# A change to a kernel

A Trainium2 kernel in raw Bass. Each change is traced through the code before it is run; then its result is given, and at the end why.

## The inputs

From the reference program:

~~~python
D_MODEL = 1024
BATCH = 1
SEQ = 1024
DEPTH = 2
CTX_LEN = 256
GRID_W = 64
F32 = jnp.float32
GLA_HEADS = 4
GLA_DK = 64
GLA_DV = 64
GLA_GATE_RANK = 16
GLA_GATE_NORM = 16.0
GLA_CHUNK = 64
DIFF_HEADS = 4
DIFF_DH = 32
DIFF_DV = 2 * DIFF_DH
SWA_HEADS = 8
SWA_KV_HEADS = 2
SWA_Q_PER_KV = SWA_HEADS // SWA_KV_HEADS
SWA_DH = 64
WINDOW = 128
BLOCK = 128
ROPE_BASE = 10000.0
GLA_QK_W = GLA_HEADS * GLA_DK
GLA_V_W = GLA_HEADS * GLA_DV
DIFF_QK_W = DIFF_HEADS * 2 * DIFF_DH
DIFF_V_W = DIFF_HEADS * DIFF_DV
SWA_Q_W = SWA_HEADS * SWA_DH
SWA_KV_W = SWA_KV_HEADS * SWA_DH
IN_SPLITS = (GLA_QK_W, GLA_QK_W, GLA_V_W, GLA_V_W, GLA_GATE_RANK, GLA_GATE_RANK,
             DIFF_QK_W, DIFF_QK_W, DIFF_V_W, SWA_Q_W, SWA_KV_W, SWA_KV_W)
IN_WIDTH = 2 * GLA_QK_W + 2 * GLA_V_W + 2 * GLA_GATE_RANK + 2 * DIFF_QK_W + DIFF_V_W + SWA_Q_W + 2 * SWA_KV_W
MIX_WIDTH = GLA_V_W + DIFF_V_W + SWA_Q_W
FFN_HIDDEN = ((8 * D_MODEL // 3 + 255) // 256) * 256
def setup_inputs(seed: int = 0) -> dict:
    key = jax.random.key(seed)
    ks = jax.random.split(key, 20)
    D = D_MODEL
    def nrm(k, shape, s):
        return jax.random.normal(k, shape, F32) * s
    return {
        'x': nrm(ks[0], (BATCH, SEQ, D), 1.0),
        'c': nrm(ks[1], (BATCH, D), 1.0),
        'ctx': nrm(ks[2], (BATCH, CTX_LEN, D), 1.0),
        'c_ctx': nrm(ks[3], (D,), 1.0),
        'w_ada': nrm(ks[4], (DEPTH, D, 6 * D), 0.5 * D ** -0.5),
        'b_ada': nrm(ks[5], (DEPTH, 6 * D), 0.02),
        'w_in': nrm(ks[6], (DEPTH, D, IN_WIDTH), D ** -0.5),
        'w_gla_gate': nrm(ks[7], (DEPTH, 2, GLA_GATE_RANK, GLA_QK_W), GLA_GATE_RANK ** -0.5),
        'b_gla_gate': nrm(ks[8], (DEPTH, 2, GLA_QK_W), 0.1),
        'gla_norm_g': 1.0 + nrm(ks[9], (DEPTH, GLA_DV), 0.02),
        'diff_lambda': nrm(ks[10], (DEPTH, 4, DIFF_DH), 0.1),
        'diff_norm_g': 1.0 + nrm(ks[11], (DEPTH, DIFF_DV), 0.02),
        'swa_sink': nrm(ks[12], (DEPTH, SWA_HEADS), 0.5),
        'w_out': nrm(ks[13], (DEPTH, MIX_WIDTH, D), MIX_WIDTH ** -0.5 * DN_BETA),
        'ln_g': 1.0 + nrm(ks[14], (DEPTH, 2, D), 0.02),
        'ln_b': nrm(ks[15], (DEPTH, 2, D), 0.02),
        'w_ffn_gate': nrm(ks[16], (DEPTH, D, FFN_HIDDEN), D ** -0.5),
        'w_ffn_up': nrm(ks[17], (DEPTH, D, FFN_HIDDEN), D ** -0.5),
        'w_ffn_down': nrm(ks[18], (DEPTH, FFN_HIDDEN, D), FFN_HIDDEN ** -0.5 * DN_BETA),
    }
def setup_inputs(seed=0):
    import zlib
    import numpy as np
    out = dict(_drawn_inputs(seed))
    spreads = {}
    factors = {'ctx': 5.035,
     'b_ada': 4.993,
     'w_gla_gate': 7.588,
     'b_gla_gate': 8.0,
     'gla_norm_g': 51.24,
     'diff_lambda': 8.0,
     'diff_norm_g': 44.266,
     'swa_sink': 200.0}
    for name, (base, spread) in spreads.items():
        noise = np.random.default_rng([zlib.crc32(name.encode()), seed]).standard_normal(out[name].shape)
        drawn = base * np.exp(spread * noise) if base else spread * noise
        out[name] = __import__('jax').numpy.asarray(drawn.astype(out[name].dtype))
    for name, factor in factors.items():
        out[name] = (out[name] * factor).astype(out[name].dtype)
    return out
~~~

## The kernel

This version passes the check below. Parts that the changes do not touch are left out, as marked.

~~~python
import math
from contextlib import ExitStack
import concourse.bass as bass
import concourse.mybir as mybir
F32 = mybir.dt.float32
F32R = mybir.dt.float32r
I32 = mybir.dt.int32
ALU = mybir.AluOpType
ACT = mybir.ActivationFunctionType
AX = mybir.AxisListType
P = 128
LAYERS = 2
D = 1024
KT = D // P
N_CTX, N_LAT = 256, 1024
T = N_CTX + N_LAT
CTX_TILES, LAT_TILES = N_CTX // P, N_LAT // P
TILES = CTX_TILES + LAT_TILES
BANK = 512
# ... lines 20 to 36 left out
NCH = T // CH
LEVELS = [64, 32, 16, 8, 4, 2, 1]
DIFF_HEADS, DIFF_DH = 4, 32
SWA_HEADS, SWA_Q_PER_KV, SWA_DH = 8, 4, 64
SWA_KEYS = N_CTX + 3 * P
# ... lines 42 to 56 left out
        self.r, self.units, self.before = r, units, before
# ... lines 58 to 76 left out
    def sem(name):
        return nc.alloc_semaphore(phase + name)
# ... lines 79 to 85 left out
        sb, ps, sem = allocators(nc, ctx, "ada_")
# ... lines 87 to 134 left out
def norm_tiles(nc, t, res, kind, layer, tiles, last):
    with nc.cleanup_on_exit(), ExitStack() as ctx:
        sb, ps, sem = allocators(nc, ctx, f"norm_{kind}{layer}_")
# ... lines 138 to 153 left out
        gate = sb(nm + "gate", [P, 2, D]) if post else None
# ... lines 155 to 157 left out
        scale = sb(nm + "scale", [P, 2, KT])
# ... lines 159 to 229 left out
        def _(sp):
# ... lines 231 to 235 left out
            def step(i, r, live):
# ... lines 237 to 242 left out
                if has_chunk(i, r - MUL, live, MUL):
                    u = r - MUL
                    l, cols = chunk(i, u)
                    bias = t["b_ada"][l:l + 1, cols].to_broadcast([2, BANK])
                    if not isinstance(i, int) or chunk_count(i, u) > 2:
                        wait_apart(sp, row_done, chunk_count(i, u) - 2, sp_passed)
                    sp.dma_start(aB[:, u % 2, :], bias).then_inc(bias_in[u % 2], 16)
# ... lines 250 to 307 left out
        def _(dve):
            if attn:
                for k in range(KT):
                    dve.wait_ge(wo_hi, k + 1)
                    dve.tensor_tensor(wolo[:, k, :], staging[k % NS], wohi[:, k, :].bitcast(F32), ALU.subtract).then_inc(wo_lo, 1)
            dve.wait_ge(const_in, const_loads)
            if modulated:
                dve.tensor_scalar(scale[:, streams[0]:2, :], scale[:, streams[0]:2, :], 1.0, None, ALU.add).then_inc(one_plus, 1)
# ... lines 316 to 327 left out
            def step(i, r, live):
                if post and live(SUM):
# ... lines 330 to 338 left out
                    dve.tensor_tensor(h[:, s, :], y, gate[:, stream(i, u), :], ALU.mult).then_inc(gated, 1)
# ... lines 340 to 372 left out
        def _(act):
# ... lines 374 to 381 left out
            def normalize(i, u, j, dst):
                s = u % 2
                act.wait_ge(mv_done[j], count(i, u))
                act.activation(sd[:, s, j:j + 1], mv[:, s, j, 1:2], ACT.Sqrt, bias=eps[:, 0:1]).then_inc(sd_done[j], 1)
# ... lines 386 to 388 left out
                act.activation(dst[:, s, :], h[:, s, :], ACT.Identity, scale=rstd[:, s, j:j + 1], bias=nmu[:, s, j:j + 1]).then_inc(normed[j], 1)
            def step(i, r, live):
# ... lines 391 to 395 left out
                if modulated and live(SPLIT):
                    u, s = r - SPLIT, (r - SPLIT) % 2
                    act.wait_ge(turned, count(i, u))
                    for k in range(KT):
                        m = act.activation(x[:, s, k * P:(k + 1) * P], TR[:, s, k, :], ACT.Identity,
                                           scale=scale[:, stream(i, u), k:k + 1], bias=shift[:, stream(i, u), k:k + 1])
# ... lines 402 to 408 left out
        def _(pool):
            pool.memset(eps[:, :], EPS).then_inc(eps_set, 1)
            for st in streams:
                if modulated:
                    for dst, at in ((shift, next_mod[1]), (scale, next_mod[2])):
                        pool.dma_start(dst[:, st, :], t["mod"][next_mod[0], 1 - st, at * D:(at + 1) * D].rearrange("(k p) -> p k", p=P)).then_inc(const_in, 16)
                if post:
                    pool.dma_start(gate[:, st, :], t["mod"][layer, 1 - st:2 - st, gate_at * D:(gate_at + 1) * D].to_broadcast([P, D])).then_inc(const_in, 16)
# ... lines 417 to 420 left out
            def step(i, r, live):
                if attn and live(0):
                    s = r % 2
                    pool.wait_ge(mix_hi, count(i, r))
                    pool.tensor_tensor(mlo[:, s, :, :], mix[:, 0, :, :], mhi[:, s, :, :].bitcast(F32), ALU.subtract).then_inc(mix_lo, 1)
# ... lines 426 to 429 left out
                if modulated and live(SPLIT):
# ... lines 431 to 433 left out
                    pool.tensor_tensor(ulo[:, :, at], x[:, s, :].rearrange("p (k n) -> p k n", k=KT), uhi[:, :, at].bitcast(F32), ALU.subtract).then_inc(u_lo, 1)
            stagger(pool, step)
def input_projection(nc, t, res, layer):
    with nc.cleanup_on_exit(), ExitStack() as ctx:
        sb, ps, sem = allocators(nc, ctx, f"in{layer}_")
# ... lines 439 to 484 left out
        def _(pool):
# ... lines 486 to 491 left out
            def split(n, i, s, first):
                pool.wait_ge(w_hi, n + 1)
                pool.tensor_tensor(wlo[:, s, :, :], raw[:, s, :].rearrange("p (k n) -> p k n", k=KT),
                                   whi[:, s, :, :].bitcast(F32), ALU.subtract).then_inc(w_ready, 1)
# ... lines 496 to 552 left out
        def _(dve):
            dve.wait_ge(rope_in, 32)
            def rope(n, i, s, table, first=False):
                m = n - PLAIN_TILES + 1
                x = stage[:, s, N_CTX:T]
                wait_apart(dve, evacuated, (n + 1) * NCHK, passed)
                dve.stream_shuffle(swap[:, s, :], x, MASK).then_inc(swapped, 1)
                dve.wait_ge(swapped, m)
                dve.tensor_tensor(x, x, cos[:, table, :], ALU.mult).then_inc(cos_done, 1)
                dve.tensor_tensor(swap[:, s, :], swap[:, s, :], sin[:, table, :], ALU.mult).then_inc(sin_done, 1)
                dve.wait_ge(cos_done, m)
                dve.wait_ge(sin_done, m)
                dve.tensor_tensor(x, x, swap[:, s, :], ALU.add).then_inc(roped, 1)
                dve.wait_ge(roped, m)
                if not first:
                    dve.wait_ge(stored_hl[s], (i - PLAIN_TILES // 2) * 32)
                dve.tensor_copy(shi[:, s, :], stage[:, s, :]).then_inc(out_hi, 1)
                dve.wait_ge(out_hi, m)
                dve.tensor_tensor(slo[:, s, :], stage[:, s, :], shi[:, s, :].bitcast(F32), ALU.subtract).then_inc(out_lo, 1)
            for s in range(2):
                rope(PLAIN_TILES + s, PLAIN_TILES // 2, s, 0, True)
            for lo, hi, table in ((T_DQ // 2 + 1, T_SQ // 2, 0), (T_SQ // 2, pairs, 1)):
                with dve.Fori(lo, hi) as i:
                    for s in range(2):
                        rope(i * 2 + s, i, s, table)
            rope(IN_TILES - 1, pairs, 0, 1)
def gated_linear_attention(nc, t, res, layer):
    with nc.cleanup_on_exit(), ExitStack() as ctx:
        sb, ps, sem = allocators(nc, ctx, f"gla{layer}_")
        nm = f"gla{layer}_"
        ident = res["ident"]
        H, STEPS, RING = 4, 5, 3
        NS = H * STEPS
        HALF = P // 2
        PAIRS = NCH // 2
        BACK = [1, 0] + list(range(NCH - 1, 1, -1))
        zs = sb(nm + "z", [P, T])
        wg = sb(nm + "wg", [P, 4, 2, HALF])
        lv = sb(nm + "levels", [P, 2 + len(LEVELS), P], F32R)
        ghi = sb(nm + "ghi", [P, NCH, 4 * P], F32R)
        glo = sb(nm + "glo", [P, NCH, 4 * P], F32R)
        kq = sb(nm + "kq", [P, 2, 2, T])
        E = sb(nm + "E", [P, 2, 2, T])
        X = sb(nm + "X", [P, RING, T])
        XAB = sb(nm + "XAB", [P, 2, 2, T])
        A = sb(nm + "A", [P, 2, NCH, P])
        V = sb(nm + "V", [P, NCH, 2 * P])
        KT_ = sb(nm + "KeT", [P, NCH, P])
        S = sb(nm + "S", [P, 2, NCH, HALF])
        dec = sb(nm + "dec", [P, 2, NCH])
        masks = sb(nm + "masks", [P, 10, HALF], I32)
        out = sb(nm + "out", [P, 2, T])
        go = sb(nm + "go", [P, 2, T])
        zero = sb(nm + "zero", [P, BANK], F32R)
        normg = sb(nm + "normg", [P, 1])
        block_mean = sb(nm + "block_mean", [P, P])
        eps = sb(nm + "eps", [P, 1])
        sd = sb(nm + "sd", [P, 2, 2 * NCH])
        rs = sb(nm + "rs", [P, 2, 2 * NCH])
        U = ps(nm + "unit", [P, 2, 3 * BANK])
        DP = ps(nm + "dist", [P, 2, BANK])
        load = {n: sem(f"gla_{n}_in") for n in ("z", "w", "lv", "v", "mask", "go", "g", "bm")}
        kq_in = [sem(f"kq_in{s}") for s in range(2)]
        tables, tables_set = 2 + len(LEVELS), sem("tables_set")
# ... lines 617 to 622 stand in the diff
        silu_done, gate_ready, squared, rs_done, og_done, stored = (
# ... lines 624 to 631 stand in the diff
            order.append(name)
            taker.append((engine, takes))
        for g in range(NS):
            h, p = divmod(g, STEPS)
            if p == 0:
                if h:
                    plan(("output", h - 1), "act", 1)
                plan(("keys", h), "act", 2)
                plan(("diagonal", h), "dve", 1)
            elif p == 1:
                plan(("level", h, 0), "act", 2)
                plan(("states", h), "dve", NCH - 1)
                plan(("level", h, 1), "act", 4)
            else:
                for l in range(2 * p - 2, min(2 * p, len(LEVELS))):
                    plan(("level", h, l), "dve", 2)
                if h == 2 and p == 3:
                    plan(("mean", 0), "act", 1)
                if h == 2 and p == 4:
                    plan(("root", 0), "dve", 1)
        for name, engine in ((("output", H - 1), "act"), (("mean", 1), "act"), (("root", 1), "dve")):
            plan(name, engine, 1)
        at = {name: n for n, name in enumerate(order)}
        def taken(name):
            engine = taker[at[name]][0]
            return sum(k for e, k in taker[:at[name] + 1] if e == engine)
        def left(name):
            return sum({"keys": 1, "level": 1, "diagonal": 1, "output": 4}.get(x[0], 0) for x in order[:at[name]])
        def made(name):
            return at[name] + 1
        pieces = [[range(4 * k, min(4 * k + 4, NCH)) for k in range(3)] if g % STEPS == 4 else [range(2 * k, 2 * k + 2) for k in range(PAIRS)]
                  for g in range(NS)]
        first_piece = [sum(len(x) for x in pieces[:g]) for g in range(NS + 1)]
        def levels_of(g):
            h, p = divmod(g, STEPS)
            return [] if p == 0 else list(range(2 * p - 2, min(2 * p, len(LEVELS))))
        def x_before(g):
            return sum(len(levels_of(j)) or 1 for j in range(g))
        def x_count(h, l):
            return x_before(h * STEPS + 1 + l // 2) + l % 2 + 1
        def ab_count(h):
            return x_before(h * STEPS) + 1
        def level_number(h, l):
            return h * len(LEVELS) + l
        def fslot(s, c):
            return U[:, s, c * HALF:(c + 1) * HALF]
        def bslot(s, c):
            return U[:, s, 3 * BANK - T // 2 + c * HALF:3 * BANK - T // 2 + (c + 1) * HALF]
        def chunk(c):
            return slice(c * P, (c + 1) * P)
        def halves(ap, m):
            return ap.rearrange("p (n h m) -> p n h m", h=2, m=m)
        UP, DOWN = slice(0, HALF), slice(HALF, P)
        @block.sync
        def _(sp):
            for base in (0, 64):
                sp.dma_start(zs[base:base + GATE_RANK, :], proj[T_Z * P:T_Z * P + GATE_RANK, 0:T]).then_inc(load["z"], 16)
                rows = slice(T_Z * P + GATE_RANK, T_Z * P + 2 * GATE_RANK)
                sp.dma_start(zs[base + GATE_RANK:base + 2 * GATE_RANK, 1:T], proj[rows, 0:T - 1]).then_inc(load["z"], 16)
                sp.dma_start(zs[base + GATE_RANK:base + 2 * GATE_RANK, 0:1], proj[rows, T - 1:T]).then_inc(load["z"], 16)
            sp.wait_ge(wg_zero, 1)
            for base in (0, 64):
                for d in range(2):
                    sp.dma_start(wg[base + d * GATE_RANK:base + (d + 1) * GATE_RANK, :, d, :],
                                 t["w_gate"][layer, d].rearrange("r (h k) -> r h k", h=H)).then_inc(load["w"], 16)
                    sp.dma_start(wg[base + 32:base + 33, :, d, :], t["b_gate"][layer, d:d + 1, :].rearrange("a (h k) -> a h k", h=H)).then_inc(load["w"], 16)
            sp.dma_start(out[:, :, :], proj[T_GV * P:(T_GV + 2) * P, 0:T].rearrange("(i p) n -> p i n", p=P)).then_inc(load["v"], 16)
            sp.dma_start(X[:, 2, 0:tables * P].rearrange("p (l n) -> p l n", n=P), t["gla_levels"]).then_inc(load["lv"], 16)
            def keys_and_queries(h):
                for rows, a, b in ((UP, T_GK, T_GQ), (DOWN, T_GQ, T_GK)):
                    for which, tile in ((0, a), (1, b)):
                        sp.dma_start(kq[rows, h % 2, which, :], proj[tile * P + h * HALF:tile * P + (h + 1) * HALF, 0:T]).then_inc(kq_in[h % 2], 16)
            keys_and_queries(0)
            keys_and_queries(1)
            sp.dma_start(go[:, :, :], proj[T_GO * P:(T_GO + 2) * P, 0:T].rearrange("(i p) n -> p i n", p=P)).then_inc(load["go"], 16)
            sp.dma_start(masks[:, :, :], t["gla_masks"]).then_inc(load["mask"], 16)
            sp.dma_start(block_mean[:, :], t["block_mean"]).then_inc(load["bm"], 16)
            for half in range(2):
                sp.dma_start(normg[half * 64:(half + 1) * 64, :], t["gla_norm_g"][layer].rearrange("(p a) -> p a", a=1)).then_inc(load["g"], 16)
            for h in range(2, H):
                sp.wait_ge(unit_done, made(("diagonal", h - 2)))
                sp.wait_ge(x_dve, x_count(h - 2, len(LEVELS) - 1))
                sp.wait_ge(x_pool, x_count(h - 2, len(LEVELS) - 1))
                keys_and_queries(h)
            for i in range(2):
                sp.wait_ge(dve_took, taken(("root", i)))
                sp.dma_start(t["mix"][i * P:(i + 1) * P, :], out[:, i, :]).then_inc(stored, 16)
            sp.wait_ge(stored, 32)
        @block.gpsimd
        def _(pool):
            pool.memset(wg[:, :, :, :], 0.0).then_inc(wg_zero, 1)
            pool.wait_ge(wg_zero, 1)
            for n, base in enumerate((0, 64)):
                pool.memset(zs[base + 32:base + 33, :], 1.0).then_inc(ones_set, 1)
                pool.wait_ge(ones_set, n + 1)
            pool.memset(S[:, :, :, :], 0.0).then_inc(zeroed, 1)
            pool.memset(dec[:, :, :], 0.0).then_inc(zeroed, 1)
            pool.memset(eps[:, :], EPS).then_inc(eps_set, 1)
# ... lines 730 to 736 stand in the diff
                if h >= 2:
                    pool.wait_ge(dve_took, taken(("states", h - 2)))
                if h:
                    pool.wait_ge(x_pool, x_before(h * STEPS))
                pool.tensor_copy(dec[UP, h % 2, 1:9], ends[UP, 1:9]).then_inc(dec_done, 1)
                pool.wait_ge(dec_done, 3 * h + 1)
                pool.tensor_copy(dec[DOWN, h % 2, 1:2], ends[DOWN, 0:1]).then_inc(dec_done, 1)
                pool.wait_ge(dec_done, 3 * h + 2)
                pool.tensor_copy(dec[DOWN, h % 2, 2:9], ends[DOWN, 9:2:-1]).then_inc(dec_done, 1)
                pool.wait_ge(dec_done, 3 * h + 3)
            for g in range(NS):
                h, p = divmod(g, STEPS)
                pool.wait_ge(e_done, first_piece[g + 1])
                if p == 0:
                    pool.wait_ge(kq_in[h % 2], 64 * (h // 2 + 1))
                    if h >= 2:
                        pool.wait_ge(unit_done, made(("output", h - 2)))
                    decays(h)
                    pool.tensor_tensor(XAB[:, h % 2, 1, :], E[:, g % 2, 1, :], kq[:, h % 2, 0, :], ALU.mult).then_inc(x_pool, 1)
                for l in levels_of(g):
                    m, v = LEVELS[l], level_number(h, l)
                    if v >= RING:
                        pool.wait_ge(unit_done, made(("level",) + divmod(v - RING, len(LEVELS))))
                    pool.tensor_tensor(halves(X[:, v % RING, :], m)[:, :, 0, :], halves(E[:, g % 2, l % 2, :], m)[:, :, 0, :],
                                       halves(kq[:, h % 2, 0, :], m)[:, :, 0, :], ALU.mult).then_inc(x_pool, 1)
        @block.tensor
        def _(pe):
            pe.wait_ge(load["z"], 96)
            pe.wait_ge(load["w"], 128)
# ... lines 766 to 772 stand in the diff
                                   wg[rows, :, :, :].rearrange("p h d k -> p (h d k)"), start=True, stop=True)
                mm.then_inc(logits, 1)
            pe.wait_ge(load["v"], 16)
            n = 0
            for i in range(2):
                for c0 in range(0, NCH, 4):
                    if n >= 2:
                        pe.wait_ge(v_copied, n - 1)
                    for c in range(c0, min(c0 + 4, NCH)):
                        mm = pe.transpose(DP[:, n % 2, (c - c0) * P:(c - c0 + 1) * P], out[:, i, chunk(c)], ident[:, :])
                    mm.then_inc(v_turned, 1)
                    n += 1
            pe.wait_ge(v_copied, 6)
            pe.wait_ge(tables_set, 2)
            def distances(g, k):
                if g >= NS or k >= len(pieces[g]):
                    return
                h, p = divmod(g, STEPS)
                w = P if p == 4 else 2 * P
                q = first_piece[g] + k
                if q >= 2:
                    pe.wait_ge(e_done, q - 1)
                for a, c in enumerate(pieces[g][k]):
                    if g == 0:
                        pe.wait_ge(glo_done, c // 2 + 1)
                    piece = DP[:, q % 2, a * w:(a + 1) * w]
                    table = lv[:, :, :].rearrange("p l n -> p (l n)")[:, 2 * p * P:2 * p * P + w]
                    pe.matmul(piece, ghi[:, c, chunk(h)], table, start=True, stop=False)
                    mm = pe.matmul(piece, glo[:, c, chunk(h)], table, start=False, stop=True)
                mm.then_inc(d_done, 1)
            def slot(name):
                n = at[name]
                if n >= 2:
                    pe.wait_ge(act_took if taker[n - 2][0] == "act" else dve_took, taken(order[n - 2]))
                return n % 2
            def keys(h):
                s = slot(("keys", h))
                pe.wait_ge(x_dve, ab_count(h))
                pe.wait_ge(x_pool, ab_count(h))
                for c in range(NCH):
                    if c == 8:
                        pe.wait_ge(bank_left, left(("keys", h)) + 1)
                    pe.transpose(fslot(s, c), XAB[UP, h % 2, 1, chunk(c)], ident[UP, UP])
                    mm = pe.transpose(bslot(s, c), XAB[DOWN, h % 2, 0, chunk(c)], ident[DOWN, DOWN])
                    if c == 1:
                        mm.then_inc(bank_left, 1)
                mm.then_inc(unit_done, 1)
            def diagonal(h):
                s = slot(("diagonal", h))
                for c in range(PAIRS):
                    if c == 4:
                        pe.wait_ge(bank_left, left(("diagonal", h)) + 1)
                    for rows, c_ in ((UP, c), (DOWN, c + PAIRS)):
                        mm = pe.matmul(U[:, s, chunk(c_)], kq[rows, h % 2, 0, chunk(c_)], kq[rows, h % 2, 1, chunk(c_)], start=True, stop=True)
                    if c == 2:
                        mm.then_inc(bank_left, 1)
                mm.then_inc(unit_done, 1)
            def states(h):
                s = slot(("states", h))
                pe.wait_ge(act_took, taken(("keys", h)))
                for j in range(NCH - 1):
                    for rows, c in ((UP, j), (DOWN, BACK[j])):
                        mm = pe.matmul(U[rows, s, j * HALF:(j + 1) * HALF], KT_[:, c, rows], V[:, c, h * HALF:(h + 1) * HALF], start=True, stop=True)
                mm.then_inc(unit_done, 1)
            def level(h, l):
# ... lines 838 to 841 left out
                for c in range(NCH):
                    x = X[:, v % RING, chunk(c)]
# ... lines 844 to 850 left out
            def output(h):
# ... lines 852 to 855 left out
                for t0, tn in ((0, BANK), (BANK, BANK), (2 * BANK, T - 2 * BANK)):
                    pe.matmul(U[:, s, t0:t0 + tn], zero[:, 0:P], zero[:, 0:tn], start=True, stop=False, skip_group_check=True)
                fence = left(("output", h))
                for k in range(NCH):
                    f, b = k, (k + PAIRS) % NCH
                    if f in (4, 8):
                        pe.wait_ge(bank_left, fence + (1 if f == 4 else 3))
                    if f > 0:
                        mm = pe.matmul(U[rows, s, chunk(f)], S[UP, h % 2, f, :], XAB[UP, h % 2, 0, chunk(f)],
# ... lines 865 to 868 left out
                        pe.wait_ge(bank_left, fence + (2 if b == 0 else 4))
                    if b != 1:
                        mm = pe.matmul(U[rows, s, chunk(b)], S[DOWN, h % 2, BACK.index(b), :], XAB[DOWN, h % 2, 1, chunk(b)],
                                       start=False, stop=False, skip_group_check=True)
                        if b in (7, 9):
                            mm.then_inc(bank_left, 1)
                for c in range(NCH):
                    mm = pe.matmul(U[rows, s, chunk(c)], V[:, c, h * HALF:(h + 1) * HALF], A[:, h % 2, c, :], start=False, stop=True, skip_group_check=True)
                mm.then_inc(unit_done, 1)
            def mean(i):
                s = slot(("mean", i))
                pe.wait_ge(squared, i + 1)
                for c in range(NCH):
                    mm = pe.matmul(U[:, s, 2 * c:2 * c + 2], square[:, chunk(c)], block_mean[:, 0:P:HALF], start=True, stop=True)
                mm.then_inc(unit_done, 1)
            def root(i):
                s = slot(("root", i))
                pe.wait_ge(rs_done, i + 1)
                for c in range(NCH):
                    for half, rows in enumerate((UP, DOWN)):
                        spread = rs[:, i, 2 * c + half:2 * c + half + 1].to_broadcast([P, HALF])
                        mm = pe.matmul(U[rows, s, chunk(c)], spread, ident[:, :], start=True, stop=True)
                mm.then_inc(unit_done, 1)
            for g in range(2):
                for k in range(len(pieces[g])):
                    distances(g, k)
            pe.wait_ge(load["bm"], 16)
            for g in range(NS):
                h, p = divmod(g, STEPS)
                distances(g + 2, 0)
                distances(g + 2, 1)
                if p == 0:
                    if h:
                        output(h - 1)
                    distances(g + 2, 2)
                    keys(h)
                    distances(g + 2, 3)
                    diagonal(h)
                elif p == 1:
                    level(h, 0)
                    distances(g + 2, 2)
                    states(h)
                    distances(g + 2, 3)
                    level(h, 1)
                else:
                    level(h, 2 * p - 2)
                    distances(g + 2, 2)
                    distances(g + 2, 3)
                    if p < 4:
                        level(h, 2 * p - 1)
                    if h == 2 and p == 3:
                        mean(0)
                    if h == 2 and p == 4:
                        root(0)
                distances(g + 2, 4)
            output(H - 1)
            mean(1)
            root(1)
        @block.scalar
# ... lines 928 to 941 stand in the diff
                q = first_piece[g] + k
                act.wait_ge(d_done, q + 1)
                if k == 0 and g >= 2:
                    act.wait_ge(x_dve, x_before(g - 1))
                    act.wait_ge(x_pool, x_before(g - 1))
                    if (g - 2) % STEPS == 0:
                        act.wait_ge(dec_done, 3 * ((g - 2) // STEPS + 1))
                c0, n = pieces[g][k][0], len(pieces[g][k])
                if g % STEPS == 4:
                    act.activation(E[:, g % 2, 0, c0 * P:(c0 + n) * P], DP[:, q % 2, 0:n * P], ACT.Exp, scale=1.0 / GATE_NORM).then_inc(e_done, 1)
                else:
                    act.activation(E[:, g % 2, :, c0 * P:(c0 + n) * P].rearrange("p l (c n) -> p c l n", n=P),
                                   DP[:, q % 2, :].rearrange("p (c l n) -> p c l n", c=2, l=2), ACT.Exp, scale=1.0 / GATE_NORM).then_inc(e_done, 1)
            def take_output(h):
                act.wait_ge(unit_done, made(("output", h)))
                rows = slice(HALF * (h % 2), HALF * (h % 2) + HALF)
                act.activation(out[rows, h // 2, :], U[rows, at[("output", h)] % 2, 0:T], ACT.Copy, scale=0.125).then_inc(act_took, 1)
            def take_keys(h):
                s = at[("keys", h)] % 2
                act.wait_ge(unit_done, made(("keys", h)))
                if h:
                    act.wait_ge(unit_done, made(("states", h - 1)))
                act.copy(KT_[:, :, UP], U[:, s, 0:T // 2].rearrange("p (c n) -> p c n", n=HALF)).then_inc(act_took, 1)
                act.copy(KT_[:, :, DOWN], U[:, s, 3 * BANK - T // 2:3 * BANK].rearrange("p (c n) -> p c n", n=HALF)).then_inc(act_took, 1)
            def take_level(h, l):
                m, s = LEVELS[l], at[("level", h, l)] % 2
                act.wait_ge(unit_done, made(("level", h, l)))
                act.wait_ge(dve_took, taken(("diagonal", h)))
                f = U[:, s, 0:T // 2].rearrange("p (c n) -> p c n", n=HALF)
                b = U[:, s, 3 * BANK - T // 2:3 * BANK].rearrange("p (c n) -> p c n", n=HALF)
                for n in range(HALF // m):
                    lo, hi, cols = slice(2 * m * n, 2 * m * n + m), slice(2 * m * n + m, 2 * m * n + 2 * m), slice(m * n, m * n + m)
                    act.copy(A[lo, h % 2, :, hi], f[lo, :, cols]).then_inc(act_took, 1)
                    act.copy(A[hi, h % 2, :, lo], b[hi, :, cols]).then_inc(act_took, 1)
            def take_mean(i):
                act.wait_ge(unit_done, made(("mean", i)))
                act.activation(sd[:, i, :], U[:, at[("mean", i)] % 2, 0:2 * NCH], ACT.Sqrt, bias=eps[:, 0:1]).then_inc(act_took, 1)
            def squares(i):
                act.wait_ge(act_took, taken(("output", 2 * i + 1)))
                if i:
                    act.wait_ge(unit_done, made(("mean", i - 1)))
                act.activation(square[:, :], out[:, i, :], ACT.Square).then_inc(squared, 1)
            for g in range(2):
                for k in range(len(pieces[g])):
                    exponential(g, k)
            for g in range(NS):
                h, p = divmod(g, STEPS)
                exponential(g + 2, 0)
                exponential(g + 2, 1)
                if p == 0 and h:
                    take_output(h - 1)
                if p == 1:
                    take_level(h, 0)
                exponential(g + 2, 2)
                if p == 0:
                    take_keys(h)
                exponential(g + 2, 3)
                if p == 1:
                    take_level(h, 1)
                if h == 2 and p == 1:
                    squares(0)
                if h == 2 and p == 3:
                    act.wait_ge(eps_set, 1)
                    take_mean(0)
                exponential(g + 2, 4)
                if h == 0 and p == 4:
                    act.wait_ge(load["go"], 16)
                    act.activation(go[:, :, :], go[:, :, :], ACT.Silu).then_inc(silu_done, 1)
            take_output(H - 1)
            squares(1)
            take_mean(1)
        @block.vector
        def _(dve):
            dve.wait_ge(load["lv"], 16)
            dve.tensor_copy(lv[:, :, :], X[:, 2, 0:tables * P].rearrange("p (l n) -> p l n", n=P)).then_inc(tables_set, 1)
# ... lines 1017 to 1028 stand in the diff
                    k = min(4, NCH - c0)
# ... lines 1030 to 1035 stand in the diff
                h, p = divmod(g, STEPS)
                ls = levels_of(g)
                if k >= max(1, len(ls)):
                    return
                dve.wait_ge(e_done, first_piece[g + 1])
                if p == 0:
                    dve.wait_ge(kq_in[h % 2], 64 * (h // 2 + 1))
                    if h >= 2:
                        dve.wait_ge(unit_done, made(("output", h - 2)))
                    dve.tensor_tensor(XAB[:, h % 2, 0, :], E[:, g % 2, 0, :], kq[:, h % 2, 1, :], ALU.mult).then_inc(x_dve, 1)
                else:
                    l = ls[k]
                    m, v = LEVELS[l], level_number(h, l)
                    if v >= RING:
                        dve.wait_ge(unit_done, made(("level",) + divmod(v - RING, len(LEVELS))))
                    dve.tensor_tensor(halves(X[:, v % RING, :], m)[:, :, 1, :], halves(E[:, g % 2, l % 2, :], m)[:, :, 1, :],
                                      halves(kq[:, h % 2, 1, :], m)[:, :, 1, :], ALU.mult).then_inc(x_dve, 1)
            def take_diagonal(h):
                s = at[("diagonal", h)] % 2
                dve.wait_ge(unit_done, made(("diagonal", h)))
                if h >= 2:
                    dve.wait_ge(unit_done, made(("output", h - 2)))
                dve.scalar_tensor_tensor(A[:, h % 2, :, :], U[:, s, 0:T].rearrange("p (c n) -> p c n", n=P), 2.0,
                                         ident[:, :].rearrange("p (a n) -> p a n", a=1).to_broadcast([P, NCH, P]), ALU.mult, ALU.mult).then_inc(dve_took, 1)
            def take_states(h):
                s, r = at[("states", h)] % 2, h % 2
                dve.wait_ge(unit_done, made(("states", h)))
                dve.wait_ge(dec_done, 3 * (h + 1))
                if h >= 2:
                    dve.wait_ge(unit_done, made(("output", h - 2)))
                for j in range(NCH - 1):
                    if j:
                        dve.wait_ge(dve_took, taken(("states", h)) - NCH + 1 + j)
                    dve.scalar_tensor_tensor(S[:, r, j + 1, :], S[:, r, j, :], dec[:, r, j:j + 1], U[:, s, j * HALF:(j + 1) * HALF],
                                             ALU.mult, ALU.add).then_inc(dve_took, 1)
            def take_level(h, l):
                m, s = LEVELS[l], at[("level", h, l)] % 2
                name = ("level", h, l)
                dve.wait_ge(unit_done, made(name))
                dve.wait_ge(act_took, taken(("level", h, 1)))
                shape = [P, NCH, HALF // m, m]
                for d in range(2):
                    dve.wait_ge(dve_took, taken(name) - 2 + d)
                    data = U[:, s, 0:T // 2] if d == 0 else U[:, s, 3 * BANK - T // 2:3 * BANK]
                    mask = masks[:, 2 * (l - 2) + d:2 * (l - 2) + d + 1, :].rearrange("p a (n m) -> p a n m", m=m).to_broadcast(shape)
                    dve.copy_predicated(A[:, h % 2, :, :].rearrange("p c (n a m) -> p c n a m", a=2, m=m)[:, :, :, 1 - d, :], mask,
                                        data.rearrange("p (c n m) -> p c n m", c=NCH, m=m)).then_inc(dve_took, 1)
            def gate_output(i):
                dve.wait_ge(act_took, taken(("output", 2 * i + 1)))
                dve.wait_ge(squared, i + 1)
                dve.wait_ge(gate_ready, 1)
                dve.tensor_tensor(out[:, i, :], out[:, i, :], go[:, i, :], ALU.mult).then_inc(og_done, 1)
            def reciprocals(i):
                dve.wait_ge(act_took, taken(("mean", i)))
                dve.reciprocal(rs[:, i, :], sd[:, i, :]).then_inc(rs_done, 1)
            def take_root(i):
                dve.wait_ge(unit_done, made(("root", i)))
                dve.wait_ge(og_done, i + 1)
                dve.tensor_tensor(out[:, i, :], out[:, i, :], U[:, at[("root", i)] % 2, 0:T], ALU.mult).then_inc(dve_took, 1)
            weigh(0, 0)
# ... lines 1096 to 1126 left out
def sliding_window_attention(nc, t, res, layer, tiles):
    with nc.cleanup_on_exit(), ExitStack() as ctx:
        sb, ps, sem = allocators(nc, ctx, f"swa{layer}_")
# ... lines 1130 to 1132 left out
        LAG, RING, PTS = 2, 3, 3
        VT = TILES + 1
        scale = SWA_DH ** -0.5
# ... lines 1136 to 1142 left out
        bias = sb(nm + "bias", [P, 3, SWA_KEYS])
# ... lines 1144 to 1198 left out
        def _(pool):
            pool.dma_start(vT[:, :], t["proj"][T_SV * P:(T_SV + 1) * P, :]).then_inc(v_in, 16)
            pool.dma_start(sink[:, :], t["swa_sink"][layer:layer + 1, :].to_broadcast([P, H])).then_inc(sink_in, 16)
            pool.dma_start(bias[:, :, :], t["swa_bias"].rearrange("a p n -> p a n")).then_inc(bias_in, 16)
# ... lines 1203 to 1265 left out
        def _(act):
# ... lines 1267 to 1269 left out
            def exponential(n, j):
# ... lines 1271 to 1276 left out
                act.activation(pr[:, n % RING, j, 0:keys], sneg[:, u % 2, 0:keys], ACT.Exp, bias=neg[:, n % RING, j:j + 1],
                               scale=-1.0, accum_out=den[:, n % RING, j:j + 1]).then_inc(exp_done, 1)
# ... lines 1279 to 1284 left out
            def sink_weight(n):
                act.wait_ge(sarg_done, n + 1)
                act.activation(es[:, n % RING, :], sarg[:, n % RING, :], ACT.Exp).then_inc(es_done, 1)
# ... lines 1288 to 1315 left out
        def _(dve):
            dve.wait_ge(sink_in, 16)
            dve.tensor_scalar(nsink[:, :], sink[:, :], -1.0, None, ALU.mult).then_inc(nsink_done, 1)
            for g, (a, n) in enumerate(VG):
                dve.wait_ge(v_hi, g + 1)
                dve.tensor_tensor(Vhl[:, a:a + n, :, 1, :], TR[:, g % 2, 0:n * P].rearrange("p (c g f) -> p c g f", g=2, f=SWA_DH),
                                  Vhl[:, a:a + n, :, 0, :].bitcast(F32), ALU.subtract).then_inc(v_lo, 1)
            dve.wait_ge(nsink_done, 1)
            dve.wait_ge(bias_in, 16)
            def shift(n, j):
# ... lines 1326 to 1334 left out
                dve.tensor_tensor_reduce(sneg[:, u % 2, 0:keys], SC[:, u % 2, 256:256 + keys], bias[:, variant(tile), 0:keys], -scale,
# ... lines 1336 to 1349 left out
            def low(m, c):
                x = first_turn[m] + c
                dve.wait_ge(hi_done, x + 1)
                dve.tensor_tensor(plo[:, x % PTS, :], TR[:, x % 2, :], phi[:, x % PTS, :].bitcast(F32), ALU.subtract).then_inc(lo_done, 1)
# ... lines 1354 to 1371 left out
def differential_attention(nc, t, res, layer, tiles):
    with nc.cleanup_on_exit(), ExitStack() as ctx:
        sb, ps, sem = allocators(nc, ctx, f"diff{layer}_")
# ... lines 1375 to 1380 left out
        scale = DIFF_DH ** -0.5
# ... lines 1382 to 1403 left out
        E = sb(nm + "e", [P, 2, 2, T])
# ... lines 1405 to 1453 left out
        def _(pe):
# ... lines 1455 to 1503 left out
            for i in range(2):
                pe.wait_ge(sq_done, i + 1)
                for a, n in KEYCH:
                    n = min(n, tn - a)
                    if n > 0:
                        mm = pe.matmul(SC[:, i, a:a + n], block_mean[:, :], E[:, 0, i, a:a + n], start=True, stop=True)
                mm.then_inc(mean_done, 1)
        @block.scalar
        def _(act):
# ... lines 1513 to 1516 left out
            act.activation(lexp[:, :], lsum[:, :], ACT.Exp).then_inc(lam_exp, 1)
            act.wait_ge(eps_set, 1)
            def step(i, r, live):
                keys = (CTX_TILES if is_ctx(i) else TILES) * P
                def exponentials(c):
# ... lines 1522 to 1524 left out
                    act.activation(E[:, r % 2, c, 0:keys], SC[:, c, 0:keys], ACT.Exp, bias=ng[:, c:c + 1], scale=scale,
# ... lines 1526 to 1544 left out
            for i in range(2):
                act.activation(E[:, 0, i, 0:tn], oT[:, i, t0:t0 + tn], ACT.Square).then_inc(sq_done, 1)
            for i in range(2):
                act.wait_ge(mean_done, i + 1)
                act.activation(E[:, 1, i, 0:tn], SC[:, i, 0:tn], ACT.Sqrt, bias=eps[:, 0:1]).then_inc(rms_done, 1)
        @block.gpsimd
        def _(pool):
# ... lines 1552 to 1558 left out
            def step(i, r, live):
                keys = (CTX_TILES if is_ctx(i) else TILES) * P
                if live(1):
# ... lines 1562 to 1567 left out
                    pool.tensor_scalar(W[:, u % 2, 0:keys], E[:, u % 2, 0, 0:keys], rden[:, u % 2, 0:1], 1.0, ALU.mult, ALU.mult).then_inc(w0_done, 1)
            stagger(pool, step)
        @block.vector
        def _(dve):
# ... lines 1572 to 1576 left out
            dve.reduce_sum(lsum[:, :], lprod[:, :, :], AX.X).then_inc(lam, 1)
            dve.wait_ge(lam_exp, 1)
            dve.tensor_tensor(ldiff[:, :], lexp[:, 1:2], lexp[:, 0:1], ALU.subtract).then_inc(lam, 1)
# ... lines 1580 to 1582 left out
            def step(i, r, live):
                keys = (CTX_TILES if is_ctx(i) else TILES) * P
                for c in range(2):
                    if live(0):
                        n = 2 * (done(i, r) - 1) + c + 1
                        dve.wait_ge(scores, n)
                        dve.reduce_max(mx[:, c:c + 1], SC[:, c, 0:keys], AX.X).then_inc(max_done, 1)
                        dve.wait_ge(max_done, n)
                        dve.tensor_scalar(ng[:, c:c + 1], mx[:, c:c + 1], -scale, None, ALU.mult).then_inc(neg_done, 1)
# ... lines 1592 to 1597 left out
                if live(1):
# ... lines 1599 to 1601 left out
                    dve.scalar_tensor_tensor(W[:, b, 0:keys], E[:, b, 1, 0:keys], r1[:, b:b + 1], W[:, b, 0:keys], ALU.mult, ALU.add).then_inc(w_done, 1)
# ... lines 1603 to 1608 left out
            for i in range(2):
                o = oT[:, i, t0:t0 + tn]
                dve.wait_ge(rms_done, i + 1)
                dve.reciprocal(E[:, 1, i, 0:tn], E[:, 1, i, 0:tn]).then_inc(inv_done, 1)
                dve.wait_ge(inv_done, i + 1)
                dve.scalar_tensor_tensor(o, o, g1[:, 0:1], E[:, 1, i, 0:tn], ALU.mult, ALU.mult).then_inc(normed, 1)
def swiglu(nc, t, res, layer, chunks):
    with nc.cleanup_on_exit(), ExitStack() as ctx:
        sb, ps, sem = allocators(nc, ctx, f"ffn{layer}_")
# ... lines 1618 to 1630 left out
        GT = ps(nm + "gate", [P, 3, BANK])
# ... lines 1632 to 1691 left out
        def _(pool):
            pool.memset(Y[:, :, :], 0.0).then_inc(y_zero, 1)
            def split(g, j):
                pool.wait_ge(w_hi, g * 6 + j + 1)
                pool.tensor_tensor(wlo[:, j % 3, :], raw[:, j % 3, :], whi[:, j % 3, :].bitcast(F32), ALU.subtract).then_inc(w_ready, 1)
            def hidden(g, f):
                for c, (t0, tn) in enumerate(chunks):
# ... lines 1699 to 1702 left out
                    pool.tensor_tensor(hlo[:, f, t0:t0 + tn], hf[:, c, 0:tn], hhi[:, f, t0:t0 + tn].bitcast(F32), ALU.subtract).then_inc(hid_ready, 1)
# ... lines 1704 to 1761 left out
def build(nc, t):
    with ExitStack() as outer:
        outer.enter_context(nc.allow_non_contiguous_dma(reason="columns of modulation and gate biases: a few KB"))
# ... lines 1765 to 1798 left out
def constants():
# ... lines 1800 to 1832 left out
    bias = np.zeros((3, P, SWA_KEYS), f)
    left, right = bias[:, :, N_CTX:N_CTX + P], bias[:, :, N_CTX + 2 * P:]
# ... lines 1835 to 1838 left out
    out["swa_bias"] = bias
# ... lines 1840 to 1880 left out
~~~

## The check

Each version is built for the chip and then run in the instruction-level simulator with its race detector on. The run must end, and the outputs must be finite and agree with the reference within bounds. A version can fail by a data race, a semaphore race, a deadlock, NaN or inf, wrong values, a read of memory that it has not written, or a refusal by the build. The simulator fills memory that was never written with NaN and refuses most reads of bytes that still belong to an earlier tile.

## Change 1, to the kernel above

~~~diff
--- before.py
+++ after.py
@@ -617,6 +617,7 @@
         wg_zero, ones_set, zeroed, eps_set = sem("wg_zero"), sem("ones_set"), sem("zeroed"), sem("eps_set")
         logits, abs_done, exp_of_abs, log_done = sem("logits"), sem("abs_done"), sem("exp_of_abs"), sem("log_done")
         g_done, ghi_done, glo_done = sem("g_done"), sem("ghi_done"), sem("glo_done")
+        min_done = sem("min_done")
         v_turned, v_copied = sem("v_turned"), sem("v_copied")
         d_done, e_done, x_dve, x_pool, dec_done = sem("d_done"), sem("e_done"), sem("x_dve"), sem("x_pool"), sem("dec_done")
         unit_done, act_took, dve_took, bank_left = sem("unit_done"), sem("act_took"), sem("dve_took"), sem("bank_left")
@@ -624,8 +625,8 @@
             sem("silu_done"), sem("gate_ready"), sem("squared"), sem("rs_done"), sem("og_done"), sem("stored"))
         block = ctx.enter_context(nc.Block())
         proj = t["proj"]
-        absx = X[:, 0:2, 0:2 * BANK]
-        gate = XAB[:, 0, :, 0:2 * BANK]
+        absx = E[:, :, :, :].rearrange("p a b n -> p (a b n)").rearrange("p (j n) -> p j n", j=PAIRS)
+        gate = XAB[:, :, :, :].rearrange("p a b n -> p (a b n)").rearrange("p (j n) -> p j n", j=PAIRS)
         square = zs
         order, taker = [], []
         def plan(name, engine, takes):
@@ -730,7 +731,7 @@
             pool.wait_ge(zeroed, 2)
             for j in range(PAIRS):
                 pool.wait_ge(ghi_done, j + 1)
-                pool.tensor_tensor(glo[:, 2 * j:2 * j + 2, :], gate[:, j % 2, :].rearrange("p (c n) -> p c n", c=2),
+                pool.tensor_tensor(glo[:, 2 * j:2 * j + 2, :], gate[:, j, :].rearrange("p (c n) -> p c n", c=2),
                                    ghi[:, 2 * j:2 * j + 2, :].bitcast(F32), ALU.subtract).then_inc(glo_done, 1)
             def decays(h):
                 ends = E[:, h * STEPS % 2, 0, :].rearrange("p (c n) -> p c n", n=P)[:, :, P - 1]
@@ -766,7 +767,8 @@
             pe.wait_ge(ones_set, 2)
             for j in range(PAIRS):
                 if j >= 2:
-                    pe.wait_ge(g_done, j - 1)
+                    pe.wait_ge(abs_done, j - 1)
+                    pe.wait_ge(min_done, j - 1)
                 for half in range(2):
                     rows = slice(64 * half, 64 * half + 33)
                     mm = pe.matmul(U[:, j % 2, half * BANK:(half + 1) * BANK], zs[rows, chunk(2 * j + half)],
@@ -928,14 +930,13 @@
         def _(act):
             for j in range(PAIRS):
                 act.wait_ge(logits, j + 1)
-                if j >= 2:
-                    act.wait_ge(g_done, j - 1)
-                x = absx[:, j % 2, :]
-                act.activation(x, U[:, j % 2, 0:2 * BANK], ACT.Abs).then_inc(abs_done, 1)
+                act.activation(absx[:, j, :], U[:, j % 2, 0:2 * BANK], ACT.Abs).then_inc(abs_done, 1)
+            for j in range(PAIRS):
                 act.wait_ge(abs_done, j + 1)
-                act.activation(x, x, ACT.Exp, scale=-1.0).then_inc(exp_of_abs, 1)
+                act.activation(absx[:, j, :], absx[:, j, :], ACT.Exp, scale=-1.0).then_inc(exp_of_abs, 1)
+            for j in range(PAIRS):
                 act.wait_ge(exp_of_abs, j + 1)
-                act.activation(x, x, ACT.Ln, bias=1.0).then_inc(log_done, 1)
+                act.activation(absx[:, j, :], absx[:, j, :], ACT.Ln, bias=1.0).then_inc(log_done, 1)
             def exponential(g, k):
                 if g >= NS or k >= len(pieces[g]):
                     return
@@ -1017,12 +1018,8 @@
             dve.wait_ge(zeroed, 2)
             dve.tensor_copy(zero[:, :].rearrange("p (c n) -> p c n", n=HALF), S[:, 0, 0:BANK // HALF, :]).then_inc(tables_set, 1)
             for j in range(PAIRS):
-                dve.wait_ge(log_done, j + 1)
-                if j >= 2:
-                    dve.wait_ge(glo_done, j - 1)
-                dve.scalar_tensor_tensor(gate[:, j % 2, :], U[:, j % 2, 0:2 * BANK], 0.0, absx[:, j % 2, :], ALU.min, ALU.subtract).then_inc(g_done, 1)
-                dve.wait_ge(g_done, j + 1)
-                dve.tensor_copy(ghi[:, 2 * j:2 * j + 2, :], gate[:, j % 2, :].rearrange("p (c n) -> p c n", c=2)).then_inc(ghi_done, 1)
+                dve.wait_ge(logits, j + 1)
+                dve.tensor_scalar(gate[:, j, :], U[:, j % 2, 0:2 * BANK], 0.0, None, ALU.min).then_inc(min_done, 1)
             n = 0
             for i in range(2):
                 for c0 in range(0, NCH, 4):
@@ -1030,6 +1027,12 @@
                     dve.wait_ge(v_turned, n + 1)
                     dve.tensor_copy(V[:, c0:c0 + k, i * P:(i + 1) * P], DP[:, n % 2, 0:k * P].rearrange("p (c f) -> p c f", f=P)).then_inc(v_copied, 1)
                     n += 1
+            for j in range(PAIRS):
+                dve.wait_ge(min_done, j + 1)
+                dve.wait_ge(log_done, j + 1)
+                dve.tensor_tensor(gate[:, j, :], gate[:, j, :], absx[:, j, :], ALU.subtract).then_inc(g_done, 1)
+                dve.wait_ge(g_done, j + 1)
+                dve.tensor_copy(ghi[:, 2 * j:2 * j + 2, :], gate[:, j, :].rearrange("p (c n) -> p c n", c=2)).then_inc(ghi_done, 1)
             def weigh(g, k):
                 if g >= NS:
                     return
~~~

### Trace

1. The diff, hunk by hunk.
 - Hunk 1 adds the semaphore `min_done`.
 - Hunk 2 moves `absx` from two slots of `X` to all of `E`, seen as 5 slots, and `gate` from half of `XAB` to all of `XAB`, also 5 slots.
 - Hunk 3 makes the pool's `glo` subtraction read `gate[:, j, :]`.
 - Hunk 4 replaces the PE's wait on `g_done` before reusing `U[:, j % 2]` by waits on `abs_done` and `min_done`.
 - Hunk 5 splits the ACT loop into three passes, Abs, Exp and Ln, and drops its `g_done` wait.
 - Hunk 6 makes DVE read `U` with a min into `gate`, after `logits` only; the `log_done` and `glo_done` waits leave this loop.
 - Hunk 7 adds the DVE subtraction and the `ghi` copy after the V copies.

2. Shapes. T is 1280. `chunk(c)` spans P = 128 columns, so NCH = 10 and PAIRS = 5. `E` and `XAB` each hold 2·2·1280 = 5120 fp32 per partition, and 5 slots of 1024 are 5120. Slot j covers flat elements 1024j to 1024j+1023. The views fit, and no space is added.

3. Semaphores of the prologue. PE trip j = 2 waits `abs_done` ≥ 1 and `min_done` ≥ 1, and trip j = 4 waits for 3 of each. Each is incremented by one engine in its own order, five times. ACT and DVE need only `logits` j+1 to supply them, so there is no cycle. The waits cover both readers of the reused `U` slot.

4. Does the V section still advance? DVE finishes five mins, then takes six V copies on `v_turned`. The PE issues the logits first and then the transposes, and waits `v_copied` ≥ 6. Per i, c0 runs 0, 4, 8, which makes three, so six in all. The subtraction loop stands after these copies and needs only `min_done`, `log_done` and `g_done`. No engine waits on a later one, so this does not deadlock.

5. ACT passes. The Exp of slot j waits `abs_done` ≥ j+1, and the Ln waits `exp_of_abs` ≥ j+1. All five slots are distinct, so the lost `g_done` wait is not needed for reuse within the prologue. The value is min(x,0) − ln(1+exp(−|x|)), as before, and it is finite.

6. New operands. `dve.tensor_scalar(gate[:, j, :], U[:, j % 2, 0:2 * BANK], 0.0, None, ALU.min)` takes one PSUM input and an SBUF output, which is legal for VectorE. The `tensor_tensor` takes two SBUF inputs that start at the same partition. Pool reads SBUF only. `gate` slot j is written by the min and the subtraction before pool reads it after `ghi_done` ≥ j+1.

7. PSUM readers in the prologue. Who reads `U[:, 0, 0:1024]` at j = 0? ACT does `act.wait_ge(logits, j + 1)` and then Abs; DVE does `dve.wait_ge(logits, j + 1)` and then the min. Both pass when `logits` reaches 1, and both read the same two banks on all 128 partitions. Before the change, DVE waited `log_done` first, which ordered it after Abs; that wait went with hunk 6. The Trainium skill, on the PSUM page, states that two engines on one bank and quadrant at once raise a collision, a ScalarE read with a VectorE read included. Nothing orders the two here: `abs_done` and `min_done` are awaited by the PE, not by each other's engine. This is a bank conflict open on every trip j = 0..4. Whether the simulator reports a read against a read is not shown by the printed lines.

8. Does the gate in `XAB` outlive its use? The first later writers are `weigh(0, 0)` into `XAB[:, 0, 0, :]` and the pool's product into `XAB[:, 0, 1, :]`. Both wait `e_done` ≥ `first_piece[1]` = 5. Five exponentials need `d_done` ≥ 5, and the last piece of g = 0 holds chunks 8 and 9, for which the PE waits `glo_done` ≥ 5. All gate reads are then over; the wait in `distances` closes this.

9. Does `absx` in `E` outlive its use? The next writer of `E` is `exponential(0, 0)` on ACT. Its only wait at g = 0 is `act.wait_ge(d_done, q + 1)` with q = 0, so `d_done` ≥ 1. The PE's first piece holds chunks 0 and 1, and for both `pe.wait_ge(glo_done, c // 2 + 1)` is `glo_done` ≥ 1. Pool raises that after `ghi_done` ≥ 1, which DVE raises at j = 0 of the new loop. The chain thus proves that slot 0 is finished, and no more.

10. What does that exponential write? It writes `E[:, 0, :, 0:256]`, both l. For l = 0 these are flat elements 0 to 255, in slot 0, which is safe. For l = 1 they are 1280 to 1535, inside slot 1 (1024 to 2047). Slot 1 is read by DVE in `dve.tensor_tensor(gate[:, j, :], gate[:, j, :], absx[:, j, :], ALU.subtract)` at j = 1, which signals `g_done` = 2.

11. Does some other wait put that read before the write? DVE issues the j = 1 subtraction after the `ghi` copy of j = 0, so its completion is not implied by `ghi_done` = 1. `v_copied` ≥ 6 and `tables_set` ≥ 2 on the PE are both raised earlier on DVE. ACT's own Ln of slot 1 is earlier in its queue, but that says nothing of DVE's read. The ACT queue waits on neither `g_done` nor `ghi_done` between the Ln loop and this exponential. The read by DVE and the write by ACT are unordered. Pool's subtraction and the matmuls make it likely that DVE is ahead in time, but that is timing and not order.

12. The other pieces. Piece k = 1 writes 256 to 511 and 1536 to 1791 after `glo_done` ≥ 2, which covers slots 0 and 1. Piece k = 2 writes 512 to 767 and 1792 to 2047, safe. Piece k = 3 writes 768 to 1023 and 2048 to 2303, slot 2, after `glo_done` ≥ 4. Piece k = 4 comes after 5. For g = 1 the writes start at flat 2560, after all of g = 0's pieces on the PE, so `glo_done` is 5. Only the very first exponential is exposed.

13. Later use of `U`. `keys(0)` takes slot 0 after `x_dve` ≥ 1, which follows `e_done` ≥ 5, and so all Abs and min reads. The old `absx` region in `X` now has fewer users, and `X[:, 2]` with the level tables is untouched.

14. Weighing. Faults of one kind stand, among them: in each trip ACT and DVE read the same PSUM banks with no order, and `exponential(0, 0)` overwrites part of `absx` slot 1 while nothing holds it behind DVE's read. The values would probably come out right under the simulator's timing, and there is no deadlock. The unordered read and write of `E` elements 1280 to 1535 is present on every schedule as a missing edge. The race detector is expected to report a data race.

Verdict before the run: it fails with a data race (chance of passing: 6 in 100).

### Result

The version failed with a data race.

~~~text
PsumBankConflict: PSUM bank conflict (core 0): DVE READ(gla0_unit) and the earlier Activation READ(gla0_unit) both use PSUM bank 0, partitions 0-31, and nothing orders them: the earlier instruction is Activation instruction #222 and engine DVE is only synchronized with Activation instructions through #221.
Prior Instruction I-3531 : ACT Activation wait:S[gla0_logits]>=1 out=[dt.float32@gla0_E_set:[[5120, 128], [1, 1024]]] in=[dt.float32@gla0_unit_set:[[3072, 128], [1, 1024]], 0, 1, 0] func=ActivationFunctionType.Abs  update:S[gla0_abs_done]++1
Current Instruction I-3866 : DVE TensorScalarPtr wait:S[gla0_logits]>=1 out=[dt.float32@gla0_XAB_set:[[5120, 128], [1, 1024]]] in=[dt.float32@gla0_unit_set:[[3072, 128], [1, 1024]], 0] op0=AluOpType.min reverse0=False op1=AluOpType.bypass reverse1=False apply_transpose=False is_tensor_scalar_addr=False is_scalar_tensor_tensor=False is_tensor_tensor_scan=False negate_second_output=False  update:S[gla0_min_done]++1
~~~

## Trying a fix

Step 7 found it: I-3531, Activation #222, is the Abs of trip 0, and I-3866 is the DVE min; both wait only `logits` ≥ 1, and DVE knows Activation through #221. Steps 9 to 11 name a second missing edge, on `E`; both need a wait.

~~~diff
--- before.py
+++ after.py
@@ -938,4 +938,5 @@
                 act.wait_ge(exp_of_abs, j + 1)
                 act.activation(absx[:, j, :], absx[:, j, :], ACT.Ln, bias=1.0).then_inc(log_done, 1)
+            act.wait_ge(g_done, 2)
             def exponential(g, k):
                 if g >= NS or k >= len(pieces[g]):
@@ -1019,5 +1020,5 @@
             dve.tensor_copy(zero[:, :].rearrange("p (c n) -> p c n", n=HALF), S[:, 0, 0:BANK // HALF, :]).then_inc(tables_set, 1)
             for j in range(PAIRS):
-                dve.wait_ge(logits, j + 1)
+                dve.wait_ge(abs_done, j + 1)
                 dve.tensor_scalar(gate[:, j, :], U[:, j % 2, 0:2 * BANK], 0.0, None, ALU.min).then_inc(min_done, 1)
             n = 0
~~~

`abs_done` ≥ j + 1 puts each min behind the Abs of its banks and, through ACT, behind the logits matmuls. `g_done` ≥ 2 holds `exponential(0, 0)` behind both subtractions whose `absx` slots it overwrites; `glo_done` covers the later pieces. The new wait follows all Ln work, and DVE's subtractions need nothing later from ACT, so no cycle forms. No space is added. Another hidden hazard is the remaining risk. Chance of passing: 90 in 100.

The patched version passed the check.

The run confirms that the two waits together satisfy the check; neither was run alone, and the patched version was not run on a chip. The patch cures both faults named and keeps the views and the split passes. It gives up the overlap of Abs and min within a trip, and holds ACT's first exponential for the second subtraction. That wait could also stand in `exponential`, before its first write.

## Why change 1 failed

The rule that decides the case is on the Trainium skill's PSUM page: accesses by two engines to one bank and quadrant must be ordered, reads against reads included. In the original kernel the `U` read stood behind `dve.wait_ge(log_done, j + 1)`, and the logarithm follows the Abs.

The second fault falls under the ordinary rule that a buffer may be overwritten only after its last read by another engine. Before the change `absx` lay in `X`, so the exponentials' writes to `E` met no pending read of it.

A run on a chip would be harmed where the `U` reads overlap: the skill reports an error status and mostly wrong data for ScalarE and VectorE reads of one bank and quadrant. This kernel on a chip was not run.

The trace in hindsight. The forecast of a failure was right, and step 7 decided it: it names both reads, the shared `logits` wait and the lost `log_done` wait.

Step 7's doubt, "Whether the simulator reports a read against a read", is settled: it does. Step 14's remark that values "would probably come out right" is a guess that no run tested.

The second fault, in steps 9 to 11, holds on a recount, but no message reached it: the only failing run reported the bank conflict. The patched version mends it with `act.wait_ge(g_done, 2)`. For the later pieces of g = 0, the counts in step 12 hold, so a count of 2 is enough.

To carry over. When a change lets VectorE and ScalarE consume the same PSUM result directly, check that the completion of one access is ordered before the other, by a direct wait or through a chain of waits, wherever both touch one bank and quadrant, even if both only read. When scratch moves into a buffer that is written later, compare flat ranges slot by slot, for each new writer, with the reads that its waits prove complete.
